# A change to a kernel

A Trainium2 kernel in Tile. Each change is traced through the code before it is run; then its result is given, and at the end why.

## The inputs

From the reference program:

~~~python
D_MODEL = 1024
BATCH = 1
SEQ = 512
DEPTH = 2
N_BRANCH = 4
MIX_W = D_MODEL // N_BRANCH
HEAD_DIM = 64
CONV_A_K = 31
NA_HEADS = MIX_W // HEAD_DIM
NA_ROWS = 8
NA_COLS = 16
GRID_W = 64
DIL_HEADS = MIX_W // HEAD_DIM
DIL_PAIRS = ((128, 1), (512, 4), (2048, 16))
SWA_Q_HEADS = MIX_W // HEAD_DIM
SWA_KV_HEADS = SWA_Q_HEADS // 2
SWA_WINDOW = 128
Q_BLOCK = 128
ROPE_THETA = 500000.0
ROPE_DIMS = HEAD_DIM // 4
D_FF = 2816
FFN_CONV_K = 3
EPS = 1e-6
NEG_INF = -1e30
IN_SIZES = (
    N_BRANCH * D_MODEL,
    2 * MIX_W,
    3 * NA_HEADS * HEAD_DIM,
    3 * DIL_HEADS * HEAD_DIM,
    SWA_Q_HEADS * HEAD_DIM,
    2 * SWA_KV_HEADS * HEAD_DIM,
)
N_IN = sum(IN_SIZES)
IN_SPLITS = [int(s) for s in np.cumsum(IN_SIZES)[:-1]]
kernel_name = 'hybrid_gated_parallel_encoder'
_drawn_inputs = setup_inputs
def setup_inputs(seed: int = 0) -> dict:
    key = jax.random.key(seed)
    ks = jax.random.split(key, 24)
    f32 = jnp.float32
    def nrm(k, shape, scale):
        return jax.random.normal(k, shape, f32) * scale
    def gain(k, shape):
        return 1.0 + 0.02 * jax.random.normal(k, shape, f32)
    return {
        'x': nrm(ks[0], (BATCH, SEQ, D_MODEL), 1.0),
        'g_mix': gain(ks[1], (DEPTH, D_MODEL)),
        'w_in': nrm(ks[2], (DEPTH, D_MODEL, N_IN), D_MODEL ** -0.5),
        'gate_b': nrm(ks[3], (DEPTH, N_BRANCH, D_MODEL), 0.01),
        'a_conv_w': nrm(ks[4], (DEPTH, CONV_A_K, MIX_W), CONV_A_K ** -0.5),
        'a_conv_b': nrm(ks[5], (DEPTH, MIX_W), 0.01),
        'a_ln_g': gain(ks[6], (DEPTH, MIX_W)),
        'a_ln_b': nrm(ks[7], (DEPTH, MIX_W), 0.01),
        'na_qn': gain(ks[8], (DEPTH, HEAD_DIM)),
        'na_kn': gain(ks[9], (DEPTH, HEAD_DIM)),
        'na_rpb': nrm(ks[10], (DEPTH, NA_HEADS, 2 * NA_ROWS - 1, 2 * NA_COLS - 1), 0.1),
        'dil_qn': gain(ks[11], (DEPTH, HEAD_DIM)),
        'dil_kn': gain(ks[12], (DEPTH, HEAD_DIM)),
        'swa_qn': gain(ks[13], (DEPTH, HEAD_DIM)),
        'swa_kn': gain(ks[14], (DEPTH, HEAD_DIM)),
        'swa_sink': nrm(ks[15], (DEPTH, SWA_Q_HEADS), 1.0),
        'w_branch': nrm(ks[16], (DEPTH, N_BRANCH, MIX_W, D_MODEL), MIX_W ** -0.5),
        'w_out': nrm(ks[17], (DEPTH, D_MODEL, D_MODEL), D_MODEL ** -0.5),
        'g_ffn': gain(ks[18], (DEPTH, D_MODEL)),
        'w_up': nrm(ks[19], (DEPTH, D_MODEL, 2 * D_FF), D_MODEL ** -0.5),
        'ffn_conv_w': nrm(ks[20], (DEPTH, FFN_CONV_K, 2 * D_FF), FFN_CONV_K ** -0.5),
        'ffn_conv_b': nrm(ks[21], (DEPTH, 2 * D_FF), 0.01),
        'w_down': nrm(ks[22], (DEPTH, D_FF, D_MODEL), D_FF ** -0.5),
    }
def setup_inputs(seed=0):
    import zlib
    import numpy as np
    out = dict(_drawn_inputs(seed))
    spreads = {}
    factors = {'g_mix': 4.214,
     'gate_b': 8.0,
     'a_conv_b': 5.786,
     'a_ln_g': 4.534,
     'a_ln_b': 8.0,
     'na_qn': 8.0,
     'na_kn': 8.0,
     'na_rpb': 5.194,
     'dil_qn': 8.0,
     'dil_kn': 8.0,
     'swa_qn': 8.0,
     'swa_kn': 8.0,
     'swa_sink': 8.0,
     'g_ffn': 2.801,
     'ffn_conv_b': 5.59}
    for name, (base, spread) in spreads.items():
        noise = np.random.default_rng([zlib.crc32(name.encode()), seed]).standard_normal(out[name].shape)
        drawn = base * np.exp(spread * noise) if base else spread * noise
        out[name] = __import__('jax').numpy.asarray(drawn.astype(out[name].dtype))
    for name, factor in factors.items():
        out[name] = (out[name] * factor).astype(out[name].dtype)
    return out
~~~

## The kernel

This version passes the check below. Parts that the changes do not touch are left out, as marked.

~~~python
from contextlib import ExitStack, nullcontext
from itertools import chain
import numpy as np
import concourse.bass as bass
from concourse import mybir
F32 = mybir.dt.float32
F32R = mybir.dt.float32r
I32 = mybir.dt.int32
AF = mybir.ActivationFunctionType
ALU = mybir.AluOpType
AX = mybir.AxisListType
PSUM = bass.MemoryType.PSUM
P = 128
L = 2
D = 1024
S = 512
KT = D // P
NB = S // P
DFF = 2816
NF = DFF // P
EPS = 1e-6
BIG = 1e30
EB = 4
LAG = 3
_PAR = {}
# ... lines 26 to 30 left out
NPAR = _npar
C_ID, C_ONE, C_DIL, C_SWA, C_COS, C_SIN = 0, 128, 136, 1032, 1416, 1480
NCST = 1544
PHASE = 24
ORDER = (1, 2, 3, 0)
COL_A, COL_NA, COL_DIL, COL_SWA = 4096, 4608, 5376, 6144
def weight_units():
# ... lines 38 to 55 left out
    for m in range(8):
        for k0, kn in ((0, 8), (8, 7), (15, 7)):
            units.append(('down', (m, k0, kn), kn * P))
    return units
UNITS = weight_units()
WLEN = sum(u[2] for u in UNITS) * P
def pack_weights(w_in, w_branch, w_out, w_up, w_down):
    out = np.empty((L, WLEN), np.float32)
    for l in range(L):
        off = 0
        for kind, a, n in UNITS:
            dst = out[l, off:off + n * P]
            off += n * P
            if kind == 'in_t':
                cols, k0, kn = a
                src = np.concatenate([w_in[l][k0 * P:(k0 + kn) * P, c:c + w] for c, w in cols], 1)
                src = src.reshape(kn, P, 512).transpose(1, 0, 2)
            elif kind == 'branch':
# ... lines 74 to 85 left out
    def put(l, name, arr):
        out[l, :, _PAR[name]:_PAR[name] + arr.shape[1]] = arr
# ... lines 88 to 97 left out
        cols, rope = [], []
# ... lines 99 to 108 left out
def na_tables(rpb):
    c_of = np.arange(S) // 8
    r_of = np.arange(S) % 8
    parts = []
    pad = np.concatenate([rpb.reshape(L, 4, -1), np.full((L, 4, 1), -BIG, np.float32)], -1)
    for blk, k0, k1 in ((1, 0, 384), (0, 0, 256), (3, 256, 512)):
        q = blk * P + np.arange(P)
        k = np.arange(k0, k1)
        cq, rq, ck, rk = c_of[q][:, None], r_of[q][:, None], c_of[k][None], r_of[k][None]
        cs = np.clip(cq - 8, 0, 48)
        ok = (ck >= cs) & (ck < cs + 16)
        idx = np.where(ok, (rk - rq + 7) * 31 + np.where(ok, ck - cq + 15, 0), 15 * 31)
        parts.append(pad[:, :, idx])
    return np.ascontiguousarray(np.concatenate(parts, -1), np.float32)
def constants():
    c = np.zeros((P, NCST), np.float32)
    c[:, C_ID:C_ID + P] = np.eye(P)
    c[:, C_ONE:C_ONE + 8] = 1.0
    p = np.arange(P)[:, None]
    d = np.arange(896)[None] - p - 384
    cnt = (np.abs(d) <= 64).astype(int) + ((d % 4 == 0) & (np.abs(d) <= 256)) + (d % 16 == 0)
    c[:, C_DIL:C_DIL + 896] = np.where(cnt > 0, np.log(np.maximum(cnt, 1)), -BIG)
    d = np.arange(384)[None] - P - p
    c[:, C_SWA:C_SWA + 384] = np.where(np.abs(d) <= 128, 0.0, -BIG)
    inv = np.power(500000.0, -(np.arange(0, 16, 2) / 16.0)).astype(np.float32)
    ang = (np.arange(S, dtype=np.float32)[:, None] * inv[None]).astype(np.float32).astype(np.float64)
    cos, sin = np.cos(ang), np.sin(ang)
    c[:, C_COS:C_COS + 64] = np.concatenate([cos, cos], 1).reshape(NB, P, 16).transpose(1, 0, 2).reshape(P, 64)
    c[:, C_SIN:C_SIN + 64] = np.concatenate([sin, -sin], 1).reshape(NB, P, 16).transpose(1, 0, 2).reshape(P, 64)
    return c
class Trunk:
    LOOK = 2
    def __init__(self, nc, tc, xT, W, PAR, TB, CST, out):
        self.nc, self.tc = nc, tc
        self.xT, self.W, self.PAR, self.TB, self.CST, self.out = xT, W, PAR, TB, CST, out
    def weights(self, upto, ahead=3000, parts=1):
        nc = self.nc
        while self.w_emitted < min(upto, len(self.w_list)):
            l, off, n = self.w_list[self.w_emitted]
            with self.tc.high_priority(offset=ahead):
                raw = self.wpool.tile([P, 1024], F32, name="w_raw", tag="w_raw", bufs=2)
                hi = self.wpool.tile([P, 1024], F32R, name="w_hi", tag="w_hi", bufs=3)
                lo = self.wpool.tile([P, 1024], F32R, name="w_lo", tag="w_lo", bufs=3)
                src = self.W[l, off:off + n * P].rearrange("(p c) -> p c", p=P)
                for i in range(parts):
                    s = slice(i * n // parts, (i + 1) * n // parts)
                    nc.sync.dma_start(raw[:, s], src[:, s])
                for i in range(parts):
                    s = slice(i * n // parts, (i + 1) * n // parts)
                    nc.scalar.activation(hi[:, s], raw[:, s], AF.Copy)
                    nc.vector.tensor_tensor(lo[:, s], raw[:, s], hi[:, s].bitcast(F32), ALU.subtract)
            self.w_ready.append((hi, lo))
            self.w_emitted += 1
    def unit(self):
        self.weights(self.w_used + self.LOOK)
        self.w_used += 1
        return self.w_ready.pop(0)
    def mm(self):
        return self.psum.tile([P, 512], F32, name="mm", tag="mm", bufs=4)
    def aux(self):
        return self.psum.tile([P, 512], F32, name="aux", tag="aux", bufs=4)
    def prod(self, ps, wh, wl, xh, xl, start, stop):
        mm = self.nc.tensor.matmul
        mm(ps, lhsT=wh, rhs=xh, start=start, stop=False)
        mm(ps, lhsT=wh, rhs=xl, start=False, stop=False)
        self.last_mm = mm(ps, lhsT=wl, rhs=xh, start=False, stop=stop)
    def after_mm(self, ins):
        info = mybir.DependencyInfo(mybir.DependencyClass.NoSync, mybir.DependencyReason.SCHED_ONLY)
        self.tc.add_manual_dep(ins.ins, self.last_mm.ins.name, info, reason="pace")
    def block(self, ps):
        hi, lo = self.unit()
        for k in range(KT):
            s = slice(k * P, (k + 1) * P)
            self.prod(ps, hi[:, s], lo[:, s], self.Xh[k], self.Xl[k], k == 0, k == KT - 1)
            if k == KT // 2 - 1:
                self.tick()
    def rsqrt(self, pool, x, shape, y):
        v = self.nc.vector
        ii = pool.tile(shape, I32, name="rs_i", tag="rs_i", bufs=2)
        q = pool.tile(shape, F32, name="rs_q", tag="rs_q", bufs=2)
        v.tensor_single_scalar(ii, x.bitcast(I32), 1, ALU.logical_shift_right)
        v.tensor_scalar(y.bitcast(I32), ii, -1.0, float(0x5f3759df), ALU.mult, ALU.add)
        for _ in range(3):
            v.scalar_tensor_tensor(q, y, -0.5, y, ALU.mult, ALU.mult)
            v.tensor_tensor(q, q, x, ALU.mult)
            v.scalar_tensor_tensor(y, q, 1.5, y, ALU.add, ALU.mult)
    def par(self, name, i, rows=slice(None)):
        c = _PAR[name] + i
        return self.prm[rows, c:c + 1]
    def start_norm(self, g):
        self.norm_g = g
        self.sqacc = self.norm.tile([P, S + PHASE], F32, name="sqacc", tag="RB", bufs=1)[:, :S]
        self.Xh, self.Xl = [], []
    def norm_tile(self, d, xn, pool):
        nc = self.nc
        g = self.par(self.norm_g, d)
        xh = self.xpool.tile([P, S], F32R, name=f"xh{d}", tag=f"xh{d}", bufs=1)
        xl = self.xpool.tile([P, S], F32R, name=f"xl{d}", tag=f"xl{d}", bufs=1)
        nc.scalar.activation(xh, xn, AF.Copy, scale=g)
        nc.vector.scalar_tensor_tensor(xl, xn, g, xh.bitcast(F32), ALU.mult, ALU.subtract)
        self.Xh.append(xh)
        self.Xl.append(xl)
        if d == 0:
            nc.scalar.activation(self.sqacc, xn, AF.Square)
        else:
            sq = pool.tile([P, S], F32, name="sq", tag="sq", bufs=2)
            nc.scalar.activation(sq, xn, AF.Square)
            nc.vector.tensor_tensor(self.sqacc, self.sqacc, sq, ALU.add)
    def finish_norm(self, delay):
        nc = self.nc
        sqacc = self.sqacc
        self.rstd = self.norm.tile([P, NB], F32, name="rstd", tag="rstd", bufs=2)
        rstd = self.rstd
        def work():
            for _ in range(delay):
                yield
            ps = self.aux()
            for b in range(NB):
                nc.tensor.matmul(ps[:, b:b + 1], lhsT=sqacc[:, b * P:(b + 1) * P],
                                 rhs=self.cst[:, C_ONE:C_ONE + 1], start=True, stop=True)
            v = self.norm.tile([P, NB], F32, name="ms", tag="ms", bufs=2)
            nc.vector.tensor_scalar(v, ps[:, 0:NB], 1.0 / D, EPS, ALU.mult, ALU.add)
            self.rsqrt(self.norm, v, [P, NB], rstd)
            dg = self.scratch()
            for b in range(NB):
                nc.vector.tensor_scalar(dg[:, b * P:(b + 1) * P], self.ident, 0.0, rstd[:, b:b + 1], ALU.mult, ALU.add)
            yield
            ps = self.aux()
            for b in range(NB):
                t = slice(b * P, (b + 1) * P)
                nc.tensor.matmul(ps[:, t], lhsT=dg[:, t], rhs=self.ident, start=True, stop=True)
            self.RB = self.norm.tile([P, S + PHASE], F32, name="RB", tag="RB", bufs=1)[:, :S]
            nc.scalar.activation(self.RB, ps, AF.Copy)
            yield
        g = work()
        self.loose.append(g)
        self.side.append(g)
    def glu(self):
        nc = self.nc
        for j in range(2):
            u = self.gp.tile([P, 542], F32, name="cv", tag="cv", bufs=4)
            nc.gpsimd.memset(u[:, 0:15], 0.0)
            nc.gpsimd.memset(u[:, 527:542], 0.0)
            ps = self.mm()
            self.block(ps)
            t = self.gp.tile([P, S], F32, name="t1", tag="t1", bufs=2)
            nc.vector.tensor_tensor(t, ps, self.RB, ALU.mult)
            th = self.gp.tile([P, S], F32, name="th", tag="th", bufs=3)
            nc.scalar.activation(th, t, AF.Tanh, scale=0.5)
            self.tick()
            ps = self.mm()
            self.block(ps)
            a = self.gp.tile([P, S], F32, name="t1", tag="t1", bufs=2)
            nc.vector.scalar_tensor_tensor(a, ps, 0.5, self.RB, ALU.mult, ALU.mult)
            nc.vector.scalar_tensor_tensor(u[:, 15:527], th, 1.0, a, ALU.add, ALU.mult)
            self.tick()
            self.glu_u.append(u)
    def conv(self):
# ... lines 267 to 269 left out
        for j in range(2):
            u = self.glu_u[j]
            acc = self.gp.tile([P, 542], F32, name="cv", tag="cv", bufs=4)[:, :S]
            w = lambda t: self.par('a_conv_w', j * 31 + t)
            v.tensor_scalar(acc, u[:, 0:S], w(0), self.par('a_conv_b', j), ALU.mult, ALU.add)
            for t in range(1, 31):
                self.after_mm(v.scalar_tensor_tensor(acc, u[:, t:t + S], w(t), acc, ALU.mult, ALU.add))
                if t % 5 != 2:
                    yield
            accs.append(acc)
        yield
        mv = self.norm.tile([P, NB, 2], F32, name="mv", tag="mv", bufs=1)
        st = self.norm.tile([P, NB, 6], F32, name="bst", tag="bst", bufs=1)
        pss = []
        for h in range(2):
# ... lines 285 to 290 left out
            for b in range(2):
                v.bn_stats(st[:, 2 * h + b, :], ps[:, b * 256:(b + 1) * 256])
                v.bn_aggr(mv[:, 2 * h + b, :], st[:, 2 * h + b, :])
            pss.append(ps)
        ve = self.norm.tile([P, NB], F32, name="ms", tag="ms", bufs=2)
        v.tensor_scalar(ve, mv[:, :, 1], 1.0, EPS, ALU.mult, ALU.add)
        r = self.norm.tile([P, NB], F32, name="rln", tag="rln", bufs=1)
        self.rsqrt(self.norm, ve, [P, NB], r)
        yield
        uns = []
        for h in range(2):
            un = self.gp.tile([P, 542], F32, name="cv", tag="cv", bufs=4)
            for b in range(2):
                tb = 2 * h + b
                v.tensor_scalar(un[:, b * 256:(b + 1) * 256], pss[h][:, b * 256:(b + 1) * 256], mv[:, tb, 0:1],
                                r[:, tb:tb + 1], ALU.subtract, ALU.mult)
            uns.append(un)
        for _ in range(2):
            yield
        yh, yl = self.y_tiles()
        for j in range(2):
            ps = self.aux()
            for tb in range(NB):
                nc.tensor.transpose(out=ps[:, tb * P:(tb + 1) * P],
                                    in_=uns[tb // 2][:, (tb % 2) * 256 + j * P:(tb % 2) * 256 + (j + 1) * P],
                                    identity=self.ident)
            z = self.gp.tile([P, 542], F32, name="cv", tag="cv", bufs=4)
            nc.scalar.activation(z[:, :S], ps, AF.Identity, scale=self.par('ln_g', j), bias=self.par('ln_b', j))
            th = self.gp.tile([P, S], F32, name="th", tag="th", bufs=3)
# ... lines 320 to 322 left out
            v.scalar_tensor_tensor(yl[:, j, :], z[:, :S], 0.5, yh[:, j, :].bitcast(F32), ALU.mult, ALU.subtract)
            yield
        self.Y[0] = (yh, yl)
    def y_tiles(self):
        return [self.gp.tile([P, 2, S], F32R, name=n, tag=n, bufs=2) for n in ("yh", "yl")]
    def token_major(self, evac):
        pss = [self.mm() for _ in range(NB)]
        mm = self.nc.tensor.matmul
        for k in range(KT):
            if k % 2 == 0:
                hi, lo = self.unit()
            s = slice((k % 2) * S, (k % 2 + 1) * S)
            for b in range(NB):
                t = slice(b * P, (b + 1) * P)
                mm(pss[b], lhsT=self.Xh[k][:, t], rhs=hi[:, s], start=k == 0, stop=False)
                mm(pss[b], lhsT=self.Xh[k][:, t], rhs=lo[:, s], start=False, stop=False)
                self.last_mm = mm(pss[b], lhsT=self.Xl[k][:, t], rhs=hi[:, s], start=False, stop=k == KT - 1)
                if k == KT - 1:
                    evac(b, pss[b])
            self.tick()
    def qk_stats(self, Q, nq, nk, rope):
        nc = self.nc
        v = nc.vector
        H = nq + nk
        ss = self.ap.tile([P, NB, 8], F32, name="ss", tag="ss", bufs=2)
        for b in range(NB):
            sq = self.ap.tile([P, S], F32, name="sqq", tag="e", bufs=EB)
            nc.scalar.activation(sq[:, :H * 64], Q[b][:, :H * 64], AF.Square)
            v.tensor_reduce(ss[:, b, :H], sq[:, :H * 64].rearrange("p (h e) -> p h e", e=64), AX.X, ALU.add)
        v.tensor_scalar(ss[:, :, :H], ss[:, :, :H], 1.0 / 64, EPS, ALU.mult, ALU.add)
        rn = self.rsqrt8(ss, H)
        Qv = [q[:, :H * 64].rearrange("p (h e) -> p h e", e=64) for q in Q]
        if rope is not None:
            g = nc.gpsimd
            for b in range(NB):
                A = self.ap.tile([P, 8, 16], F32, name="rA", tag="rA", bufs=1)
                B = self.ap.tile([P, 8, 16], F32, name="rB", tag="rB", bufs=1)
                for t, h0, h1 in ((rope, 0, nq), (rope + 1, nq, H)):
                    x = Qv[b][:, h0:h1, 0:16]
                    c = self.rope_c[t][:, b, :].unsqueeze(1).broadcast_to([P, h1 - h0, 16])
                    s = self.rope_s[t][:, b, :].unsqueeze(1).broadcast_to([P, h1 - h0, 16])
                    g.tensor_tensor(A[:, h0:h1], x, c, ALU.mult)
                    g.tensor_tensor(B[:, h0:h1], x, s, ALU.mult)
                g.tensor_tensor(Qv[b][:, :, 0:8], A[:, :H, 0:8], B[:, :H, 8:16], ALU.add)
                g.tensor_tensor(Qv[b][:, :, 8:16], A[:, :H, 8:16], B[:, :H, 0:8], ALU.add)
        for b in range(NB):
            v.tensor_tensor(Qv[b], Qv[b], rn[:, b, :H].unsqueeze(2).broadcast_to([P, H, 64]), ALU.mult)
        return Q, Qv
    def qk_norm(self, Q, Qv, nq, nk, gcol):
        nc = self.nc
        v = nc.vector
        QS, KH, KL = (self.ap.tile([P, 4, S], F32R, name=n, tag=n, bufs=1) for n in ("QS", "KH", "KL"))
        self.qk = (QS, KH, KL)
        halves = (slice(0, 64), slice(64, 128))
        nat = lambda t: t.rearrange("p (r c) -> p c r", r=8) if gcol == 0 else t
        ord_ = lambda t: t.rearrange("p (c r) -> p c r", r=8) if gcol == 0 else t
        def pair(j):
            ps = self.aux()
            for b in range(NB):
                nc.tensor.transpose(out=ps[:, b * P:(b + 1) * P], in_=Q[b][:, j * P:(j + 1) * P],
                                    identity=self.ident)
            return ps
        def split(ps, rows, g, hi, lo):
            src = nat(ps[rows])
            nc.scalar.activation(ord_(hi), src, AF.Copy, scale=g)
            v.scalar_tensor_tensor(ord_(lo), src, g, ord_(hi.bitcast(F32)), ALU.mult, ALU.subtract)
        gq, gk = self.qg[:, gcol:gcol + 1], self.qg[:, gcol + 1:gcol + 2]
        for j in range(nk // 2):
            ps = pair(nq // 2 + j)
            for e, rows in enumerate(halves):
                split(ps, rows, gk[rows], KH[rows, 2 * j + e], KL[rows, 2 * j + e])
        for e, (rows, oth) in enumerate((halves, halves[::-1])):
            for t in (KH.bitcast(F32), KL.bitcast(F32)):
                nc.sync.dma_start(t[oth, e:nk:2], t[rows, e:nk:2])
        yield
        for j in range(nq // 2):
            ps = pair(j)
            for e, (rows, oth) in enumerate((halves, halves[::-1])):
                split(ps, rows, gq[rows], QS[rows, 2 * j + e], QS[oth, 2 * j + e])
        for _ in range(3):
            yield
    def rsqrt8(self, ss, H):
        x = ss[:, :, :H]
        v = self.nc.vector
        y = self.ap.tile([P, NB, 8], F32, name="r8_y", tag="r8_y", bufs=2)
        q = self.ap.tile([P, NB, 8], F32, name="r8_q", tag="r8_q", bufs=1)
        yy, q = y[:, :, :H], q[:, :, :H]
        ii = q.bitcast(I32)
        v.tensor_single_scalar(ii, x.bitcast(I32), 1, ALU.logical_shift_right)
        v.tensor_scalar(yy.bitcast(I32), ii, -1.0, float(0x5f3759df), ALU.mult, ALU.add)
        for _ in range(3):
            v.scalar_tensor_tensor(q, yy, -0.5, yy, ALU.mult, ALU.mult)
            v.tensor_tensor(q, q, x, ALU.mult)
            v.scalar_tensor_tensor(yy, q, 1.5, yy, ALU.add, ALU.mult)
        return y
    def new_Q(self):
        return [self.ap.tile([P, S], F32, name="Q", tag="Q", bufs=4) for _ in range(NB)]
    def new_V(self):
        return self.ap.tile([P, NB, 4, P], F32R, name="V", tag="V", bufs=2)
    def evac_v(self, V, b, ps, nh):
        nc = self.nc
        s = self.rstd[:, b:b + 1]
        src = ps.rearrange("p (h e) -> p h e", e=64)
        nc.scalar.activation(V[:, :nh, 0:64], src, AF.Copy, scale=s)
        nc.vector.scalar_tensor_tensor(V[:, :nh, 64:128], src, s, V[:, :nh, 0:64].bitcast(F32), ALU.mult,
                                       ALU.subtract)
    def evac_q(self, Q, n=S):
        def evac(b, ps):
            self.nc.scalar.activation(Q[b][:, :n], ps[:, :n], AF.Copy, scale=self.rstd[:, b:b + 1])
        return evac
    def project_qk(self, rope):
        Q = self.new_Q()
        self.token_major(self.evac_q(Q))
        return self.qk_stats(Q, 4, 4, rope)
    def project_v(self, Vn, Vd):
        vn = [self.ap.tile([P, 2, 4, P], F32R, name=n, tag=n, bufs=2) for n in ("pth", "ptl")]
        turn = self.dram.tile([S // 8, 8, 4 * P], F32, name="turn", tag="turn", bufs=1)
        def evac(b, ps):
            t = vn[b // 2][:, b % 2]
            self.evac_v(t, b, ps[:, :256], 4)
            for e in range(2):
                self.nc.sync.dma_start(turn[:, 2 * b + e],
                                       t[64 * e:64 * e + 64].bitcast(F32).rearrange("p h x -> p (h x)"))
            self.evac_v(Vd[:, b], b, ps[:, 256:], 4)
        self.token_major(evac)
        self.nc.sync.dma_start(Vn.bitcast(F32).rearrange("p b h x -> p b (h x)"),
                               turn.rearrange("(b c) r x -> (c r) b x", b=NB))
    def project_swa(self, V):
        Q = self.new_Q()
        copy = self.evac_q(Q, 384)
        def evac(b, ps):
            copy(b, ps)
            self.evac_v(V[:, b], b, ps[:, 384:512], 2)
        self.token_major(evac)
        return self.qk_stats(Q, 4, 2, 2)
    def attention(self, l, kind, V, yi):
        nc = self.nc
        v = nc.vector
        QS, KH, KL = self.qk
        yh, yl = self.y_tiles()
        half = lambda e: slice(64 * e, 64 * e + 64)
        blocks = lambda i: (0, 4) if kind == 'dil' else (max(0, i - 1), min(4, i + 2))
        tabs, yfs, pts = {}, {}, {}
        def scores(h, i):
            hk = h // 2 if kind == 'swa' else h
            if kind == 'na' and i == 0:
                tab = self.ap.tile([P, 896], F32, name="tab", tag="tab", bufs=1)
                nc.sync.dma_start(tab, self.TB[l, h])
                tabs[h] = tab
            k0, k1 = blocks(i)
            n = (k1 - k0) * P
            ps = self.aux()
# ... lines 475 to 485 left out
            e = self.ap.tile([P, S], F32, name="e", tag="e", bufs=EB)
            mx = self.ap.tile([P, 1], F32, name="mx", tag="rl", bufs=4)
            nm = self.ap.tile([P, 1], F32, name="nm", tag="nm", bufs=4)
# ... lines 489 to 492 left out
            ls = self.ap.tile([P, 1], F32, name="ls", tag="ls", bufs=4)
            nc.scalar.activation(e[:, :n], e[:, :n], AF.Exp, bias=nm, accum_out=ls)
            if kind == 'swa':
                sk = self.ap.tile([P, 1], F32, name="sk", tag="sk", bufs=4)
                nc.scalar.activation(sk, self.par('sink', h), AF.Exp, bias=nm)
                v.tensor_tensor(ls, ls, sk, ALU.add)
            rl = self.ap.tile([P, 1], F32, name="rl", tag="rl", bufs=4)
# ... lines 500 to 502 left out
        def transposes(h, i, e):
            hf, u = i // 2, i % 2
            if u == 0:
                pts[h, hf] = [self.ap.tile([P, 4, 256], F32R, name=n, tag=n, bufs=2) for n in ("pth", "ptl")]
# ... lines 507 to 519 left out
        def values(h, hf):
# ... lines 521 to 534 left out
            if h % 2 == 0 and hf == 0:
                yfs[h // 2] = self.ap.tile([P, S], F32, name="yf", tag="yf", bufs=1)
            yf = yfs[h // 2]
            tmp = self.ap.tile([64, 256], F32, name="ytmp", tag="ytmp", bufs=1)
# ... lines 539 to 561 left out
    def gates(self, n):
        nc = self.nc
        v = nc.vector
        ths = []
        for d in range(8):
            ps = self.mm()
            self.block(ps)
            t1 = self.gp.tile([P, S], F32, name="t1", tag="t1", bufs=2)
            v.tensor_tensor(t1, ps, self.RB, ALU.mult)
            th = self.gp.tile([P, S], F32, name="th", tag="th", bufs=3)
            nc.scalar.activation(th, t1, AF.Tanh, scale=0.5, bias=self.gbh[:, n * 8 + d:n * 8 + d + 1])
            ths.append(th)
            self.tick()
            if d in (2, 6):
                bu = self.unit()
            if d >= 2:
                self.branch(n, d - 2, bu, ths[d - 2])
        for d in (6, 7):
            self.branch(n, d, bu, ths[d])
    def branch(self, n, d, bu, th):
        nc = self.nc
        v = nc.vector
        while self.Y[n] is None:
            self.tick()
        yh, yl = self.Y[n]
        ps = self.mm()
        for k in range(2):
            s = slice(((d % 4) * 2 + k) * P, ((d % 4) * 2 + k + 1) * P)
            self.prod(ps, bu[0][:, s], bu[1][:, s], yh[:, k, :], yl[:, k, :], k == 0, k == 1)
        if n == ORDER[0]:
            m = self.gp.tile([P, S], F32, name="mx", tag="mx", bufs=8)
# ... lines 593 to 596 left out
        t = self.gp.tile([P, S], F32, name="t1", tag="t1", bufs=2)
        v.scalar_tensor_tensor(t, th, 1.0, ps, ALU.add, ALU.mult)
        (v if n == ORDER[3] and d >= 6 else nc.gpsimd).tensor_tensor(m, m, t, ALU.add)
        if n == ORDER[3]:
            mh = self.op.tile([P, S], F32R, name=f"mh{d}", tag=f"mh{d}", bufs=1)
            ml = self.op.tile([P, S], F32R, name=f"ml{d}", tag=f"ml{d}", bufs=1)
            nc.scalar.activation(mh, m, AF.Copy, scale=0.5)
            v.scalar_tensor_tensor(ml, m, 0.5, mh.bitcast(F32), ALU.mult, ALU.subtract)
            self.MH.append((mh, ml))
    def tick(self):
        for g in list(self.side):
            with self.tc.issue_after(self.last_mm.ins) if g not in self.loose else nullcontext():
                r = next(g, 'end')
            if r == 'end':
                self.side.remove(g)
            if r in ('end', 'free') and g is self.head:
                self.head = None
                self.activate()
        return bool(self.side)
    def activate(self):
        if self.head is None and self.waiting:
            self.head = self.waiting.pop(0)
            self.side.append(self.head)
    def queue(self, g):
        self.waiting.append(g)
        self.activate()
    def finish(self, g):
        while g in self.side or g in self.waiting:
            self.tick()
    def update(self, d, ps, pool, last):
        nc = self.nc
        xr = pool.tile([P, S], F32, name="xr", tag="xr", bufs=2)
        nc.sync.dma_start(xr, self.xres[d])
        xn = pool.tile([P, S], F32, name="xn", tag="xn", bufs=2)
        nc.vector.tensor_tensor(xn, ps, xr, ALU.add)
        if last:
            nc.sync.dma_start(self.out[d], xn)
        else:
            nc.sync.dma_start(self.xnew[d], xn)
            self.norm_tile(d, xn, pool)
    def new_res(self):
        return [self.dram.tile([P, S], F32, name=f"res{d}", tag=f"res{d}", bufs=2) for d in range(KT)]
    def ffn(self):
        nc = self.nc
        v = nc.vector
        U = []
        for i in range(4):
            u = self.fp.tile([P, 514 + (4 * PHASE if i == 3 else 0)], F32, name=f"U{i}", tag=f"U{i}", bufs=1)
            nc.gpsimd.memset(u[:, 0:1], 0.0)
            nc.gpsimd.memset(u[:, 513:514], 0.0)
            U.append(u)
        F = []
        for i in range(NF):
# ... lines 650 to 654 left out
            for s in range(2):
# ... lines 656 to 659 left out
                y = self.fp.tile([P, S], F32, name=f"cy{s}", tag=f"cy{s}", bufs=2)
# ... lines 661 to 665 left out
                if s == 0:
                    th = self.fp.tile([P, S], F32, name="fth", tag="fth", bufs=2)
# ... lines 668 to 671 left out
            fh = self.fp.tile([P, S], F32R, name=f"fh{i}", tag=f"fh{i}", bufs=1)
            fl = self.fp.tile([P, S], F32R, name=f"fl{i}", tag=f"fl{i}", bufs=1)
# ... lines 674 to 677 left out
    def run(self):
        nc, tc = self.nc, self.tc
        with ExitStack() as st:
            pool = lambda name, **k: st.enter_context(tc.tile_pool(name=name, bufs=1, **k))
            self.const = pool("const")
            self.xpool = pool("xparts")
            self.wpool = pool("weights")
            self.norm = pool("norm")
            self.psum = pool("psum", space=PSUM)
# ... lines 687 to 692 left out
                    off += n * P
            self.w_emitted = self.w_used = 0
            self.w_ready = []
            self.side, self.waiting, self.head, self.loose = [], [], None, []
            self.cst = self.const.tile([P, NCST], F32, name="cst", tag="cst", bufs=1)
            self.ident = self.cst[:, C_ID:C_ID + P]
            self.prm = self.const.tile([P, NPAR], F32, name="prm", tag="prm", bufs=1)
            warm = self.const.tile([P, 1], F32, name="warm", tag="warm", bufs=1)
            nc.vector.memset(warm, 0.0)
            nc.scalar.activation(warm, warm, AF.Exp)
            nc.sync.dma_start(self.prm[:, 0:16], self.PAR[0][:, 0:16])
            with tc.tile_pool(name="first", bufs=1, reuse_waits="tile") as first:
                self.start_norm('g_mix')
                for d in range(KT):
                    xn = first.tile([P, S], F32, name="xn", tag="xn", bufs=8)
                    nc.sync.dma_start(xn, self.xT[d])
                    if d == 0:
                        self.weights(1, 0, 2)
                    self.norm_tile(d, xn, first)
                    if d in (1, 3):
                        self.weights(2 + d // 2, 0)
                    if d == 2:
                        nc.sync.dma_start(self.prm[:, 16:], self.PAR[0][:, 16:])
                nc.sync.dma_start(self.cst, self.CST)
                self.finish_norm(2)
            self.xres = [self.xT[d] for d in range(KT)]
            for l in range(L):
                self.layer(l)
    def load_prm(self, l):
        self.prm = self.const.tile([P, NPAR], F32, name="prm", tag="prm", bufs=1)
        self.nc.sync.dma_start(self.prm, self.PAR[l])
    def layer(self, l):
        tc = self.tc
        last = l == L - 1
        self.derive_params()
        self.Y, self.mixed, self.MH, self.glu_u = [None] * 4, [], [], []
        with tc.tile_pool(name="gate", bufs=1, reuse_waits="tile") as self.gp:
            with tc.tile_pool(name="attn", bufs=1, reuse_waits="tile") as self.ap:
                self.scratch = lambda: self.gp.tile([P, S], F32, name="dg", tag="t1", bufs=2)
                late = lambda n: iter([None] * n)
                Q = self.project_qk(None)
                V = self.new_V()
                self.queue(chain(late(3), self.qk_norm(*Q, 4, 4, 0), self.attention(l, 'na', V, 1)))
                Vd = self.new_V()
                self.project_v(V, Vd)
                Q = self.project_qk(0)
                self.queue(chain(self.qk_norm(*Q, 4, 4, 2), self.attention(l, 'dil', Vd, 2)))
                self.glu()
                self.side.append(self.conv())
                V = self.new_V()
                Q = self.project_swa(V)
                self.queue(chain(self.qk_norm(*Q, 4, 2, 4), self.attention(l, 'swa', V, 3)))
                for n in ORDER[:3]:
                    self.gates(n)
                while self.side:
                    self.tick()
            with tc.tile_pool(name="outp", bufs=1, reuse_waits="tile") as self.op:
                self.gates(ORDER[3])
                self.xnew = self.new_res()
                self.start_norm('g_ffn')
                for d in range(KT):
                    ps = self.mm()
                    hi, lo = self.unit()
                    for k in range(KT):
                        s = slice(k * P, (k + 1) * P)
                        self.prod(ps, hi[:, s], lo[:, s], self.MH[k][0], self.MH[k][1], k == 0, k == KT - 1)
                    self.update(d, ps, self.op, False)
                self.xres = self.xnew
                self.finish_norm(0)
        with tc.tile_pool(name="ffn", bufs=1, reuse_waits="tile") as self.fp:
            self.scratch = lambda: self.fp.tile([P, S], F32, name="dg", tag="cy0", bufs=2)
            F = self.ffn()
            if not last:
                self.load_prm(l + 1)
                self.xnew = self.new_res()
                self.start_norm('g_mix')
            for m in range(KT):
                ps = self.mm()
                for k0, kn in ((0, 8), (8, 7), (15, 7)):
                    hi, lo = self.unit()
                    for j in range(kn):
                        k = k0 + j
                        s = slice(j * P, (j + 1) * P)
                        self.prod(ps, hi[:, s], lo[:, s], F[k][0], F[k][1], k == 0, k == NF - 1)
                self.update(m, ps, self.fp, last)
            if not last:
                self.xres = self.xnew
                self.finish_norm(2)
    def derive_params(self):
        nc = self.nc
        gb = self.const.tile([P, 32], F32, name="gbh", tag="gbh", bufs=2)
        o = _PAR['gate_b']
        nc.vector.tensor_scalar(gb, self.prm[:, o:o + 32], 0.5, None, ALU.mult)
        self.gbh = gb
        o = _PAR['qkg']
        qg = self.const.tile([P, 6], F32, name="qg", tag="qg", bufs=2)
        for t in range(6):
            nc.vector.tensor_scalar(qg[:, t:t + 1], self.prm[:, o + t:o + t + 1], 0.125 if t % 2 == 0 else 1.0,
                                    None, ALU.mult)
        self.qg = qg
        o = _PAR['ropeg']
        self.rope_c, self.rope_s = [], []
        for t in range(4):
            g = self.prm[:, o + 16 * t:o + 16 * t + 16].unsqueeze(1).broadcast_to([P, NB, 16])
            for c0, lst, nm in ((C_COS, self.rope_c, 'rc'), (C_SIN, self.rope_s, 'rs')):
                r = self.const.tile([P, NB, 16], F32, name=f"{nm}{t}", tag=f"{nm}{t}", bufs=1)
                nc.vector.tensor_tensor(r, self.cst[:, c0:c0 + 64].rearrange("p (b e) -> p b e", b=NB), g, ALU.mult)
                lst.append(r)
def kernel(**inputs):
    import concourse.bacc as _bacc
    import concourse.tile as _tile
    from concourse.bass_utils import run_bass_kernel_spmd as _run
    i = {k: np.asarray(a) for k, a in inputs.items()}
    arrays = {
        'xT': np.ascontiguousarray(i['x'][0].T.reshape(KT, P, S)),
        'W': pack_weights(i['w_in'], i['w_branch'], i['w_out'], i['w_up'], i['w_down']),
        'PAR': pack_params(i),
        'TB': na_tables(i['na_rpb']),
        'CST': constants(),
    }
    nc = _bacc.Bacc("TRN2", target_bir_lowering=False, num_devices=1)
    args = [nc.dram_tensor(k, a.shape, F32, kind="ExternalInput").ap() for k, a in arrays.items()]
    out = nc.dram_tensor("outT", (KT, P, S), F32, kind="ExternalOutput").ap()
    with _tile.TileContext(nc) as tc:
        Trunk(nc, tc, *args, out).run()
    r = _run(nc, [arrays], core_ids=[0])
    return np.ascontiguousarray(np.asarray(r.results[0]["outT"]).reshape(D, S).T).reshape(1, S, D)
~~~

## The check

Each version is built for the chip and then run in the instruction-level simulator with its race detector on. The run must end, and the outputs must be finite and agree with the reference within bounds. A version can fail by a data race, a semaphore race, a deadlock, NaN or inf, wrong values, a read of memory that it has not written, or a refusal by the build. The simulator fills memory that was never written with NaN and refuses most reads of bytes that still belong to an earlier tile. Tile gives a tile its slot at its first write; tiles of one tag take their slots in the order in which the code first writes them, while other ready work may be reordered; a deadlock over slots is found when the kernel is built. The race detector takes semaphore waits and drains, with what follows from them, as order. Queue order serves between TensorE's matmuls and transposes, except in the row-tile case below; on another engine it does not order a compute instruction's write after an earlier compute instruction's read, whatever the distance. It also counts as data races, when nothing orders them, two engines on one PSUM bank and 32-partition quadrant, reads included; two matmuls from different row tiles of one tiling mode into one bank and quadrant; and two Pool instructions in which different Q7 cores both read or both write the same 16 partitions, the cores being counted from each operand's start partition. A wait on an engine's compute instruction covers its earlier compute instructions. Most reads of SBUF or PSUM bytes last written under another tensor's name are refused, padding included.

## Change 1, to the kernel above

~~~diff
--- before.py
+++ after.py
@@ -1,4 +1,4 @@
-from contextlib import ExitStack, nullcontext
+from contextlib import ExitStack
 from itertools import chain
 import numpy as np
 import concourse.bass as bass
@@ -31,6 +31,7 @@
 NPAR = _npar
 C_ID, C_ONE, C_DIL, C_SWA, C_COS, C_SIN = 0, 128, 136, 1032, 1416, 1480
 NCST = 1544
+WARM = 9
 PHASE = 24
 ORDER = (1, 2, 3, 0)
 COL_A, COL_NA, COL_DIL, COL_SWA = 4096, 4608, 5376, 6144
@@ -141,7 +142,7 @@
     def __init__(self, nc, tc, xT, W, PAR, TB, CST, out):
         self.nc, self.tc = nc, tc
         self.xT, self.W, self.PAR, self.TB, self.CST, self.out = xT, W, PAR, TB, CST, out
-    def weights(self, upto, ahead=3000, parts=1):
+    def weights(self, upto, ahead=3000, parts=1, queue=None):
         nc = self.nc
         while self.w_emitted < min(upto, len(self.w_list)):
             l, off, n = self.w_list[self.w_emitted]
@@ -152,7 +153,7 @@
                 src = self.W[l, off:off + n * P].rearrange("(p c) -> p c", p=P)
                 for i in range(parts):
                     s = slice(i * n // parts, (i + 1) * n // parts)
-                    nc.sync.dma_start(raw[:, s], src[:, s])
+                    (queue or nc.sync).dma_start(raw[:, s], src[:, s])
                 for i in range(parts):
                     s = slice(i * n // parts, (i + 1) * n // parts)
                     nc.scalar.activation(hi[:, s], raw[:, s], AF.Copy)
@@ -222,7 +223,7 @@
         def work():
             for _ in range(delay):
                 yield
-            ps = self.aux()
+            ps = self.mm()
             for b in range(NB):
                 nc.tensor.matmul(ps[:, b:b + 1], lhsT=sqacc[:, b * P:(b + 1) * P],
                                  rhs=self.cst[:, C_ONE:C_ONE + 1], start=True, stop=True)
@@ -233,6 +234,7 @@
             for b in range(NB):
                 nc.vector.tensor_scalar(dg[:, b * P:(b + 1) * P], self.ident, 0.0, rstd[:, b:b + 1], ALU.mult, ALU.add)
             yield
+            yield
             ps = self.aux()
             for b in range(NB):
                 t = slice(b * P, (b + 1) * P)
@@ -240,9 +242,7 @@
             self.RB = self.norm.tile([P, S + PHASE], F32, name="RB", tag="RB", bufs=1)[:, :S]
             nc.scalar.activation(self.RB, ps, AF.Copy)
             yield
-        g = work()
-        self.loose.append(g)
-        self.side.append(g)
+        self.side.append(work())
     def glu(self):
         nc = self.nc
         for j in range(2):
@@ -325,21 +325,31 @@
         self.Y[0] = (yh, yl)
     def y_tiles(self):
         return [self.gp.tile([P, 2, S], F32R, name=n, tag=n, bufs=2) for n in ("yh", "yl")]
-    def token_major(self, evac):
-        pss = [self.mm() for _ in range(NB)]
+    def token_major(self, evac, banks=None):
+        pss = [(banks or self.mm)() for _ in range(NB)]
         mm = self.nc.tensor.matmul
-        for k in range(KT):
+        def prods(b, k):
+            t, s = slice(b * P, (b + 1) * P), slice((k % 2) * S, (k % 2 + 1) * S)
+            mm(pss[b], lhsT=self.Xh[k][:, t], rhs=hi[:, s], start=k == 0, stop=False)
+            mm(pss[b], lhsT=self.Xh[k][:, t], rhs=lo[:, s], start=False, stop=False)
+            self.last_mm = mm(pss[b], lhsT=self.Xl[k][:, t], rhs=hi[:, s], start=False, stop=k == KT - 1)
+        for k in range(KT - 2):
             if k % 2 == 0:
                 hi, lo = self.unit()
-            s = slice((k % 2) * S, (k % 2 + 1) * S)
             for b in range(NB):
-                t = slice(b * P, (b + 1) * P)
-                mm(pss[b], lhsT=self.Xh[k][:, t], rhs=hi[:, s], start=k == 0, stop=False)
-                mm(pss[b], lhsT=self.Xh[k][:, t], rhs=lo[:, s], start=False, stop=False)
-                self.last_mm = mm(pss[b], lhsT=self.Xl[k][:, t], rhs=hi[:, s], start=False, stop=k == KT - 1)
-                if k == KT - 1:
-                    evac(b, pss[b])
+                prods(b, k)
             self.tick()
+        hi, lo = self.unit()
+        for b in range(NB):
+            prods(b, KT - 2)
+            prods(b, KT - 1)
+            if not banks:
+                evac(b, pss[b])
+            if b % 2 == 1:
+                self.tick()
+        if banks:
+            for b in range(NB):
+                evac(b, pss[b])
     def qk_stats(self, Q, nq, nk, rope):
         nc = self.nc
         v = nc.vector
@@ -387,19 +397,22 @@
             nc.scalar.activation(ord_(hi), src, AF.Copy, scale=g)
             v.scalar_tensor_tensor(ord_(lo), src, g, ord_(hi.bitcast(F32)), ALU.mult, ALU.subtract)
         gq, gk = self.qg[:, gcol:gcol + 1], self.qg[:, gcol + 1:gcol + 2]
+        steps = [[] for _ in range(4)]
         for j in range(nk // 2):
-            ps = pair(nq // 2 + j)
-            for e, rows in enumerate(halves):
-                split(ps, rows, gk[rows], KH[rows, 2 * j + e], KL[rows, 2 * j + e])
-        for e, (rows, oth) in enumerate((halves, halves[::-1])):
-            for t in (KH.bitcast(F32), KL.bitcast(F32)):
-                nc.sync.dma_start(t[oth, e:nk:2], t[rows, e:nk:2])
-        yield
+            steps[0 if gcol == 0 else j].append(('k', j))
         for j in range(nq // 2):
-            ps = pair(j)
-            for e, (rows, oth) in enumerate((halves, halves[::-1])):
-                split(ps, rows, gq[rows], QS[rows, 2 * j + e], QS[oth, 2 * j + e])
-        for _ in range(3):
+            steps[1 if gcol == 0 else nk // 2 + j].append(('q', j))
+        for todo in steps:
+            for what, j in todo:
+                ps = pair(j if what == 'q' else nq // 2 + j)
+                for e, (rows, oth) in enumerate((halves, halves[::-1])):
+                    h = 2 * j + e
+                    if what == 'q':
+                        split(ps, rows, gq[rows], QS[rows, h], QS[oth, h])
+                        continue
+                    split(ps, rows, gk[rows], KH[rows, h], KL[rows, h])
+                    for t in (KH.bitcast(F32), KL.bitcast(F32)):
+                        nc.sync.dma_start(t[oth, h], t[rows, h])
             yield
     def rsqrt8(self, ss, H):
         x = ss[:, :, :H]
@@ -430,9 +443,9 @@
         def evac(b, ps):
             self.nc.scalar.activation(Q[b][:, :n], ps[:, :n], AF.Copy, scale=self.rstd[:, b:b + 1])
         return evac
-    def project_qk(self, rope):
+    def project_qk(self, rope, banks=None):
         Q = self.new_Q()
-        self.token_major(self.evac_q(Q))
+        self.token_major(self.evac_q(Q), banks)
         return self.qk_stats(Q, 4, 4, rope)
     def project_v(self, Vn, Vd):
         vn = [self.ap.tile([P, 2, 4, P], F32R, name=n, tag=n, bufs=2) for n in ("pth", "ptl")]
@@ -605,7 +618,7 @@
             self.MH.append((mh, ml))
     def tick(self):
         for g in list(self.side):
-            with self.tc.issue_after(self.last_mm.ins) if g not in self.loose else nullcontext():
+            with self.tc.issue_after(self.last_mm.ins):
                 r = next(g, 'end')
             if r == 'end':
                 self.side.remove(g)
@@ -693,7 +706,7 @@
                     off += n * P
             self.w_emitted = self.w_used = 0
             self.w_ready = []
-            self.side, self.waiting, self.head, self.loose = [], [], None, []
+            self.side, self.waiting, self.head = [], [], None
             self.cst = self.const.tile([P, NCST], F32, name="cst", tag="cst", bufs=1)
             self.ident = self.cst[:, C_ID:C_ID + P]
             self.prm = self.const.tile([P, NPAR], F32, name="prm", tag="prm", bufs=1)
@@ -702,19 +715,24 @@
             nc.scalar.activation(warm, warm, AF.Exp)
             nc.sync.dma_start(self.prm[:, 0:16], self.PAR[0][:, 0:16])
             with tc.tile_pool(name="first", bufs=1, reuse_waits="tile") as first:
+                z = first.tile([P, S], F32R, name="zero", tag="zero", bufs=1)
+                nc.gpsimd.memset(z.bitcast(F32), 0.0)
+                ps = self.aux()
+                for i in range(WARM):
+                    nc.tensor.matmul(ps, lhsT=z[:, :P], rhs=z, start=True, stop=True)
                 self.start_norm('g_mix')
                 for d in range(KT):
                     xn = first.tile([P, S], F32, name="xn", tag="xn", bufs=8)
                     nc.sync.dma_start(xn, self.xT[d])
                     if d == 0:
-                        self.weights(1, 0, 2)
+                        self.weights(1, 0, 2, nc.scalar)
                     self.norm_tile(d, xn, first)
                     if d in (1, 3):
                         self.weights(2 + d // 2, 0)
                     if d == 2:
                         nc.sync.dma_start(self.prm[:, 16:], self.PAR[0][:, 16:])
                 nc.sync.dma_start(self.cst, self.CST)
-                self.finish_norm(2)
+                self.finish_norm(7)
             self.xres = [self.xT[d] for d in range(KT)]
             for l in range(L):
                 self.layer(l)
@@ -730,9 +748,9 @@
             with tc.tile_pool(name="attn", bufs=1, reuse_waits="tile") as self.ap:
                 self.scratch = lambda: self.gp.tile([P, S], F32, name="dg", tag="t1", bufs=2)
                 late = lambda n: iter([None] * n)
-                Q = self.project_qk(None)
+                Q = self.project_qk(None, self.aux)
                 V = self.new_V()
-                self.queue(chain(late(3), self.qk_norm(*Q, 4, 4, 0), self.attention(l, 'na', V, 1)))
+                self.queue(chain(late(3 if l else 5), self.qk_norm(*Q, 4, 4, 0), self.attention(l, 'na', V, 1)))
                 Vd = self.new_V()
                 self.project_v(V, Vd)
                 Q = self.project_qk(0)
@@ -750,13 +768,20 @@
                 self.gates(ORDER[3])
                 self.xnew = self.new_res()
                 self.start_norm('g_ffn')
-                for d in range(KT):
-                    ps = self.mm()
-                    hi, lo = self.unit()
-                    for k in range(KT):
-                        s = slice(k * P, (k + 1) * P)
-                        self.prod(ps, hi[:, s], lo[:, s], self.MH[k][0], self.MH[k][1], k == 0, k == KT - 1)
-                    self.update(d, ps, self.op, False)
+                for d in range(0, KT, 2):
+                    cuts = (0, KT - 2, KT) if d == 0 else (0, KT)
+                    pss, ws = [self.mm(), self.mm()], []
+                    for k0, k1 in zip(cuts, cuts[1:]):
+                        for e in range(2):
+                            if k0 == 0:
+                                ws.append(self.unit())
+                            hi, lo = ws[e]
+                            for k in range(k0, k1):
+                                s = slice(k * P, (k + 1) * P)
+                                self.prod(pss[e], hi[:, s], lo[:, s], self.MH[k][0], self.MH[k][1], k == 0,
+                                          k == KT - 1)
+                            if k1 == KT:
+                                self.update(d + e, pss[e], self.op, False)
                 self.xres = self.xnew
                 self.finish_norm(0)
         with tc.tile_pool(name="ffn", bufs=1, reuse_waits="tile") as self.fp:
@@ -777,7 +802,7 @@
                 self.update(m, ps, self.fp, last)
             if not last:
                 self.xres = self.xnew
-                self.finish_norm(2)
+                self.finish_norm(0)
     def derive_params(self):
         nc = self.nc
         gb = self.const.tile([P, 32], F32, name="gbh", tag="gbh", bufs=2)
~~~

### Trace

1. The hunks in order:
   - imports: `nullcontext` dropped. `WARM = 9` added.
   - `weights`: a `queue` argument, used for the DMA into `raw`.
   - `finish_norm`: the statistics bank moves from tag `aux` to `mm`, one `yield` is added before the `RB` matmuls, and `loose` is gone.
   - `token_major`: bank source selectable, last two k taken per block, evacuation position changed.
   - `qk_norm`: four steps, one DMA per head for KH/KL.
   - `project_qk`: passes `banks`. `tick`: always `issue_after`.
   - `run`: a `zero` tile, nine matmuls into one `aux` bank, first weight DMA on the scalar queue, delay 7.
   - `layer`: `self.aux` banks for the first projection, `late(5)` in layer 0, output projection in pairs.
   - last `finish_norm(2)` becomes 0.

2. `weights`: `(queue or nc.sync).dma_start`. The scalar queue is HWDGE and the copy is plain F32, HBM to SBUF, so it is legal. `parts=2` gives two column halves, each followed by its own reader. Tile supplies the waits.

3. Warm-up: who writes `z` before the matmul reads it? `nc.gpsimd.memset(z.bitcast(F32), 0.0)` writes all 128x512 of the same tile, in SBUF. Reading as F32R after F32-view writes also occurs with `KH.bitcast(F32)` and `Vn.bitcast(F32)`, there by DMA. Whether the builder treats a memset differently is not shown. The output is 512 fp32, one bank, and all nine matmuls are on TensorE with full rows, so queue order serves. Nothing reads the bank. Its slot frees after the ninth matmul.

4. First projection, layer 0. Does `evac` read `rstd` before it is written? Ticks: k = 0..5 gives six, then b=1 and b=3 give two, eight in all. `finish_norm(7)`: ticks 1 to 7 end at the delay yields, and tick 8 runs the statistics and `self.rsqrt(self.norm, v, [P, NB], rstd)`. With `banks` set, the evacuations follow the whole loop, after tick 8. So `rstd` is traced as written one tick before its first reader: tight, but closed.

5. Banks in that projection: the warm tile plus four `pss` are five `aux` tiles over four slots; the fifth waits only for warm matmuls that need nothing later. The statistics now take `self.mm()`, and no `mm` is in use in layer 0. Had they stayed in `aux`, all four would be held by `pss` whose evacuation needs `rstd`, a cycle. The move to `mm` removes it. `RB` then comes on tick 10, in `project_v`.

6. Layer 1, delay 0: tick 1 writes `rstd`, tick 2 is the added yield, tick 3 asks for `aux` while four `pss` hold all slots. Is this a deadlock? The `RB` matmuls wait for a slot freed by `evac(0)`. That needs `rstd` (done on tick 1) and the remaining matmuls k=3..7 of `pss[0]`. Those do not depend on `RB`. `issue_after` puts the `RB` matmuls behind `last_mm`, not later matmuls behind them, and ready work may be reordered. All four `pss` had their first write at k=0, so slot order is `pss` first, `RB` fifth. The `RB` activation stands earlier in ScalarE's code than the evacuations, but it is not ready, so they may pass it. `dg` holds one of two `t1` slots with no other `t1` user until `glu`. No cycle.

7. `token_major` body: units are taken for k=0, 2, 4 and 6, four as before. `prods` reads `hi, lo` from the enclosing scope at call time, and `start` is only at k=0, `stop` only at k=7. Each bank belongs to one group, so the block-wise order of the last two k leaves the accumulation intact. In `mm` mode, `evac(b)` comes after k=7 of that b.

8. Does attention read `Vn` before `project_v` fills it? Layer 1: three late ticks, four steps, attention from tick 8, which is the b=3 tick, before the `Vn` DMA is traced. Before the change attention also began on tick 8: three late, K, q, then the rest of four yields. All `evac` calls precede tick 8 in both. In layer 0 attention begins on tick 10, later. What its first turns read is partly left out, but their position has not moved earlier.

9. `qk_norm` coverage. nk=4, gcol=2: k0, k1, q0, q1 in steps 0 to 3. gcol=0: both k in step 0, both q in step 1. nk=2: k0, q0, q1, empty. All end with four yields. Copies: `t[oth, h] <- t[rows, h]` with e = h mod 2 matches `e:nk:2`. Each follows the split that wrote its source half, and the other half is a disjoint partition range. Every half of each KH/KL head is written before attention. Destination slices are [64, 512] with dim 0 as partitions.

10. `Q` slots (4) at `project_swa`: the dilated `q` pairs may be traced later than the sliding-window evacuations. Those evacuations then wait for the transposes, which use `aux` and earlier data and do not need the new `Q`. No printed line closes a cycle.

11. Output projection: for d=0, `cuts` is (0, 6, 8). Units are appended on the first pass and reused from `ws` on the second. Two live units plus one prefetched fit `w_hi` bufs=3: the second `unit()` emits n+2 only. Two `mm` banks of four. `update` runs in d order and `norm_tile` appends in order.

12. `issue_after(self.last_mm.ins)`: every tick follows a `prods` or `prod`, and the warm matmuls do not need `last_mm`. It exists.

13. FFN norm: `finish_norm(0)` now traces `RB` on tick 3 rather than 2. Does `ffn` use `self.RB` after only two ticks? It would then name the earlier `RB`, whose one slot `sqacc` needs. The `block` calls each give one tick, and the lines that place the first use are left out. This stays open, and it is the sharpest remaining risk. For `glu` and `gates` many more ticks have passed.

14. Weighing: no printed line shows a race, a cycle or an unwritten read. The riskiest new access is the `aux` request of `RB` while four banks are held. It is closed by `ps = self.mm()`, which lets `rstd` and so the evacuations finish first. Open points are the hidden tick count in `ffn` and the memset seen as F32R. The forecast is a pass, with the `ffn` tick the main doubt.

Verdict before the run: it passes the check (chance of passing: 66 in 100).

### Result

The version passed the check.

## Why change 1 passed

A near version read memory that it had not written, or went out of bounds:

~~~text
RuntimeError: Attempt to read data for sbuf tensor rstd_188 (id: 51) accessed memory that's uninitialized
~~~

From that version to this one:

~~~diff
--- before.py
+++ after.py
@@ -32,5 +32,5 @@
 C_ID, C_ONE, C_DIL, C_SWA, C_COS, C_SIN = 0, 128, 136, 1032, 1416, 1480
 NCST = 1544
-WARM = 10
+WARM = 9
 PHASE = 24
 ORDER = (1, 2, 3, 0)
@@ -224,5 +224,5 @@
             for _ in range(delay):
                 yield
-            ps = self.aux()
+            ps = self.mm()
             for b in range(NB):
                 nc.tensor.matmul(ps[:, b:b + 1], lhsT=sqacc[:, b * P:(b + 1) * P],
@@ -326,6 +326,6 @@
     def y_tiles(self):
         return [self.gp.tile([P, 2, S], F32R, name=n, tag=n, bufs=2) for n in ("yh", "yl")]
-    def token_major(self, evac):
-        pss = [self.mm() for _ in range(NB)]
+    def token_major(self, evac, banks=None):
+        pss = [(banks or self.mm)() for _ in range(NB)]
         mm = self.nc.tensor.matmul
         def prods(b, k):
@@ -344,7 +344,11 @@
             prods(b, KT - 2)
             prods(b, KT - 1)
-            evac(b, pss[b])
+            if not banks:
+                evac(b, pss[b])
             if b % 2 == 1:
                 self.tick()
+        if banks:
+            for b in range(NB):
+                evac(b, pss[b])
     def qk_stats(self, Q, nq, nk, rope):
         nc = self.nc
@@ -440,7 +444,7 @@
             self.nc.scalar.activation(Q[b][:, :n], ps[:, :n], AF.Copy, scale=self.rstd[:, b:b + 1])
         return evac
-    def project_qk(self, rope):
+    def project_qk(self, rope, banks=None):
         Q = self.new_Q()
-        self.token_major(self.evac_q(Q))
+        self.token_major(self.evac_q(Q), banks)
         return self.qk_stats(Q, 4, 4, rope)
     def project_v(self, Vn, Vd):
@@ -729,5 +733,5 @@
                         nc.sync.dma_start(self.prm[:, 16:], self.PAR[0][:, 16:])
                 nc.sync.dma_start(self.cst, self.CST)
-                self.finish_norm(6)
+                self.finish_norm(7)
             self.xres = [self.xT[d] for d in range(KT)]
             for l in range(L):
@@ -745,7 +749,7 @@
                 self.scratch = lambda: self.gp.tile([P, S], F32, name="dg", tag="t1", bufs=2)
                 late = lambda n: iter([None] * n)
-                Q = self.project_qk(None)
+                Q = self.project_qk(None, self.aux)
                 V = self.new_V()
-                self.queue(chain(late(3), self.qk_norm(*Q, 4, 4, 0), self.attention(l, 'na', V, 1)))
+                self.queue(chain(late(3 if l else 5), self.qk_norm(*Q, 4, 4, 0), self.attention(l, 'na', V, 1)))
                 Vd = self.new_V()
                 self.project_v(V, Vd)
~~~

The riskiest point is the first projection of layer 0, where `evac` scales by `self.rstd` and `finish_norm` writes that tile only after its delay ticks. Tile orders a read after the writes traced before it, so the writer must come first in the code.

In this version `token_major` ticks six times for k = 0 to 5, then after b = 1 and b = 3. With `finish_norm(7)` the eighth tick runs the statistics and `rsqrt`. `if banks:` moves all four evacuations behind that tick.

The near version had `finish_norm(6)`, so `rstd` was written on tick 7, after b = 1, and `evac(b, pss[b])` stood inside the loop. `evac` for b = 0 and b = 1 was thus traced before any write. The message, a read of uninitialized `rstd_188`, fits exactly this. The message does not name the layer; layer 0 is likely, since in layer 1 the delay is 0 and `rstd` is written on tick 1.

Holding four `aux` banks until after the statistics would have made a cycle, had the statistics also asked for `aux`. `ps = self.mm()` prevents it. That cycle was not run.

The rule comes from the code and the message.

On a chip. No chip run of this version is shown, and a pass in the simulator leaves that open.

The trace in hindsight. The forecast was right. Steps 4 and 5 decided it: eight ticks, a delay of 7, evacuations after the loop, and statistics in an `mm` bank.

Step 4 is false in "one tick before its first reader": tick 8 itself writes `rstd` and the evacuations follow with no tick between. Its conclusion stands.

Steps 8 and 13 leaned on left-out lines of `attention` and `ffn`. The pass settles for this check, build and simulator together, that `ffn` does not break on the later `RB`, that the zeroed tile is accepted as F32R, and that no slot cycle arises in steps 6 and 10.

To carry over. When generator ticks place a producer, count the ticks to its write and to each consumer in trace order, per layer. When consumers are postponed with their banks held, and these banks fill the slots of their tag, check that the producer does not need a bank of the same tag.
